# Moving the low part of the second half of h for tiles 3 to 7 from the Vector engine to GpSimd, with a new semaphore and reworked waits

A Trainium2 kernel in raw Bass, reviewed for correctness before it was run.

## The reference

~~~python
import jax, jax.numpy as jnp
from jax import lax
import numpy as np
D_MODEL = 1024
BATCH = 1
SEQ = 1024
DEPTH = 1
HEAD_DIM = 64
N_HEADS = 8
N_KV_HEADS = 2
GQA_GROUP = N_HEADS // N_KV_HEADS
ATTN_WIDTH = N_HEADS * HEAD_DIM
KV_WIDTH = N_KV_HEADS * HEAD_DIM
POOL_WIDTH = D_MODEL // 2
POOL_WINDOWS = (2, 4, 8, 16)
N_POOL_GROUPS = len(POOL_WINDOWS)
POOL_GROUP_DIM = POOL_WIDTH // N_POOL_GROUPS
MAX_POOL_WINDOW = max(POOL_WINDOWS)
IN_WIDTH = ATTN_WIDTH + 2 * KV_WIDTH + POOL_WIDTH
MIX_WIDTH = ATTN_WIDTH + POOL_WIDTH
WINDOW = 128
BLOCK = 128
ROT_DIM = HEAD_DIM // 4
ROPE_THETA = 500000.0
D_FF = 4 * D_MODEL
N_MOD = 6
EPS = 1e-6
MAX_START = 1024
kernel_name = "hybrid_swa_sink_pool_adaln_block"
def rms_norm(x, g):
    xf = x.astype(jnp.float32)
    y = xf * lax.rsqrt(jnp.mean(xf * xf, axis=-1, keepdims=True) + EPS)
    return (y * g.astype(jnp.float32)).astype(x.dtype)
def apply_partial_rope(x, cos, sin):
    half = ROT_DIM // 2
    x1 = x[..., :half]
    x2 = x[..., half:ROT_DIM]
    cos = cos.astype(x.dtype)
    sin = sin.astype(x.dtype)
    return jnp.concatenate([x1 * cos - x2 * sin, x2 * cos + x1 * sin, x[..., ROT_DIM:]], axis=-1)
def band_mask(n_blocks):
    n = jnp.arange(n_blocks)[:, None, None]
    i = jnp.arange(BLOCK)[None, :, None]
    j = jnp.arange(2 * BLOCK)[None, None, :]
    qpos = n * BLOCK + i
    kpos = (n - 1) * BLOCK + j
    return (kpos <= qpos) & (qpos - kpos < WINDOW) & (kpos >= 0)
def sliding_window_sink_attention(q, k, v, sinks):
    B, S = q.shape[0], q.shape[1]
    nb = S // BLOCK
    qb = q.reshape(B, nb, BLOCK, N_KV_HEADS, GQA_GROUP, HEAD_DIM)
    kb = k.reshape(B, nb, BLOCK, N_KV_HEADS, HEAD_DIM)
    vb = v.reshape(B, nb, BLOCK, N_KV_HEADS, HEAD_DIM)
    pad = ((0, 0), (1, 0), (0, 0), (0, 0), (0, 0))
    k_band = jnp.concatenate([jnp.pad(kb[:, :-1], pad), kb], axis=2)
    v_band = jnp.concatenate([jnp.pad(vb[:, :-1], pad), vb], axis=2)
    scores = jnp.einsum('bnqhgd,bnkhd->bnhgqk', qb, k_band).astype(jnp.float32)
    scores = scores * (HEAD_DIM ** -0.5)
    mask = band_mask(nb)[None, :, None, None]
    scores = jnp.where(mask, scores, jnp.float32(-1e30))
    sink = jnp.broadcast_to(sinks.astype(jnp.float32).reshape(1, 1, N_KV_HEADS, GQA_GROUP, 1, 1),
                            scores.shape[:-1] + (1,))
    probs = jax.nn.softmax(jnp.concatenate([scores, sink], axis=-1), axis=-1)[..., :-1]
    out = jnp.einsum('bnhgqk,bnkhd->bnqhgd', probs.astype(v.dtype), v_band)
    return out.reshape(B, S, ATTN_WIDTH)
def multiscale_pool(u):
    S = u.shape[1]
    uf = u.astype(jnp.float32)
    cs = jnp.cumsum(uf, axis=1)
    cs_pad = jnp.pad(cs, ((0, 0), (MAX_POOL_WINDOW, 0), (0, 0), (0, 0)))
    t = jnp.arange(S)
    means = []
    for g, w in enumerate(POOL_WINDOWS):
        win_sum = cs[:, :, g] - cs_pad[:, MAX_POOL_WINDOW - w:MAX_POOL_WINDOW - w + S, g]
        count = jnp.minimum(t + 1, w).astype(jnp.float32)[None, :, None]
        means.append(win_sum / count)
    mean = jnp.stack(means, axis=2)
    return (mean - uf).astype(u.dtype)
def setup_inputs(seed: int = 0) -> dict:
    key = jax.random.key(seed)
    ks = jax.random.split(key, 20)
    f32 = jnp.float32
    nrm = lambda k, shape, s: jax.random.normal(k, shape, f32) * s
    x = nrm(ks[0], (BATCH, SEQ, D_MODEL), 1.0)
    c = nrm(ks[1], (BATCH, D_MODEL), 1.0)
    start = jax.random.randint(ks[2], (BATCH, 1), 0, MAX_START, dtype=jnp.int32)
    positions = (start + jnp.arange(SEQ, dtype=jnp.int32)[None, :]).astype(jnp.int32)
    return {
        "x": x,
        "c": c,
        "positions": positions,
        "w_ada": nrm(ks[3], (DEPTH, D_MODEL, N_MOD * D_MODEL), 0.5 * D_MODEL ** -0.5),
        "b_ada": nrm(ks[4], (DEPTH, N_MOD * D_MODEL), 0.01),
        "norm1_g": 1.0 + nrm(ks[5], (DEPTH, D_MODEL), 0.05),
        "w_in": nrm(ks[6], (DEPTH, D_MODEL, IN_WIDTH), D_MODEL ** -0.5),
        "q_norm_g": 1.0 + nrm(ks[7], (DEPTH, HEAD_DIM), 0.05),
        "k_norm_g": 1.0 + nrm(ks[8], (DEPTH, HEAD_DIM), 0.05),
        "attn_sinks": nrm(ks[9], (DEPTH, N_HEADS), 0.5),
        "pool_w": nrm(ks[10], (DEPTH, N_POOL_GROUPS, POOL_GROUP_DIM, POOL_GROUP_DIM), POOL_GROUP_DIM ** -0.5),
        "pool_scale": 1.0 + nrm(ks[11], (DEPTH, POOL_WIDTH), 0.1),
        "w_o": nrm(ks[12], (DEPTH, MIX_WIDTH, D_MODEL), MIX_WIDTH ** -0.5),
        "norm2_g": 1.0 + nrm(ks[13], (DEPTH, D_MODEL), 0.05),
        "w_mlp_in": nrm(ks[14], (DEPTH, D_MODEL, D_FF), D_MODEL ** -0.5),
        "w_mlp_out": nrm(ks[15], (DEPTH, D_FF, D_MODEL), D_FF ** -0.5),
    }
def reference(x, c, positions, w_ada, b_ada, norm1_g, w_in, q_norm_g, k_norm_g, attn_sinks,
              pool_w, pool_scale, w_o, norm2_g, w_mlp_in, w_mlp_out):
    B, S, D = x.shape
    inv_freq = ROPE_THETA ** (-jnp.arange(0, ROT_DIM, 2, dtype=jnp.float32) / ROT_DIM)
    ang = positions.astype(jnp.float32)[..., None] * inv_freq
    cos, sin = jnp.cos(ang), jnp.sin(ang)
    cos_q, sin_q = cos[:, :, None, None, :], sin[:, :, None, None, :]
    cos_k, sin_k = cos[:, :, None, :], sin[:, :, None, :]
    c_act = jax.nn.silu(c)
    h_res = x
    for l in range(DEPTH):
        mod = (c_act @ w_ada[l] + b_ada[l])[:, None, :]
        sh1, sc1, g1, sh2, sc2, g2 = jnp.split(mod, N_MOD, axis=-1)
        h = rms_norm(h_res, norm1_g[l]) * (1.0 + sc1) + sh1
        proj = h @ w_in[l]
        q = proj[..., :ATTN_WIDTH].reshape(B, S, N_KV_HEADS, GQA_GROUP, HEAD_DIM)
        k = proj[..., ATTN_WIDTH:ATTN_WIDTH + KV_WIDTH].reshape(B, S, N_KV_HEADS, HEAD_DIM)
        v = proj[..., ATTN_WIDTH + KV_WIDTH:ATTN_WIDTH + 2 * KV_WIDTH].reshape(B, S, N_KV_HEADS, HEAD_DIM)
        u = proj[..., ATTN_WIDTH + 2 * KV_WIDTH:].reshape(B, S, N_POOL_GROUPS, POOL_GROUP_DIM)
        q = apply_partial_rope(rms_norm(q, q_norm_g[l]), cos_q, sin_q)
        k = apply_partial_rope(rms_norm(k, k_norm_g[l]), cos_k, sin_k)
        attn_out = sliding_window_sink_attention(q, k, v, attn_sinks[l])
        pooled = multiscale_pool(u)
        pool_out = jnp.einsum('bsgc,gcd->bsgd', pooled, pool_w[l])
        pool_out = pool_out.reshape(B, S, POOL_WIDTH) * pool_scale[l]
        mixed = jnp.concatenate([attn_out, pool_out], axis=-1) @ w_o[l]
        h_res = h_res + g1 * mixed
        h2 = rms_norm(h_res, norm2_g[l]) * (1.0 + sc2) + sh2
        ff = jnp.square(jax.nn.relu(h2 @ w_mlp_in[l])) @ w_mlp_out[l]
        h_res = h_res + g2 * ff
    return h_res
_drawn_inputs = setup_inputs
def setup_inputs(seed=0):
    import zlib
    import numpy as np
    out = dict(_drawn_inputs(seed))
    spreads = {}
    factors = {'b_ada': 3.505,
     'norm1_g': 5.162,
     'q_norm_g': 8.0,
     'k_norm_g': 8.0,
     'attn_sinks': 200.0,
     'pool_scale': 2.726,
     'norm2_g': 7.256}
    for name, (base, spread) in spreads.items():
        noise = np.random.default_rng([zlib.crc32(name.encode()), seed]).standard_normal(out[name].shape)
        drawn = base * np.exp(spread * noise) if base else spread * noise
        out[name] = __import__('jax').numpy.asarray(drawn.astype(out[name].dtype))
    for name, factor in factors.items():
        out[name] = (out[name] * factor).astype(out[name].dtype)
    return out
~~~

## The kernel before

This version passed the check below.

Parts that the change does not touch are left out, as marked.

~~~python
from contextlib import ExitStack
import concourse.bass as bass
import numpy as np
from concourse import mybir
P = 128
F32 = mybir.dt.float32
F32R = mybir.dt.float32r
BF16 = mybir.dt.bfloat16
I32 = mybir.dt.int32
ALU = mybir.AluOpType
ACT = mybir.ActivationFunctionType
AX_X = mybir.AxisListType.X
HEAD_DIM = 64
POOL_WINDOWS = (2, 4, 8, 16)
ROT_DIM = HEAD_DIM // 4
HALF = ROT_DIM // 2
ROPE_THETA = 500000.0
EPS = 1e-6
MAX_WINDOW = max(POOL_WINDOWS)
MASKED = -1e30
FB = 256
RING = 4
# ... lines 23 to 26 left out
ROUND_MAGIC = 12582912.0
PI_LIMIT = 3.1415925
# ... lines 29 to 33 left out
def build(nc, x, c, positions, w_ada, b_ada, norm1_g, w_in, q_norm_g, k_norm_g, attn_sinks,
          pool_w, pool_scale, w_o, norm2_g, w_mlp_in, w_mlp_out, out):
    S, D = x.shape[1], x.shape[2]
    IN = w_in.shape[2]
    FF = w_mlp_in.shape[2]
    NH = attn_sinks.shape[1]
    PW = pool_scale.shape[1]
    AW = NH * HEAD_DIM
    KVW = (IN - AW - PW) // 2
    NKV = KVW // HEAD_DIM
    G = NH // NKV
    NP = pool_w.shape[1]
    NT = S // P
    KD = D // P
    NBLK = FF // FB
    NK = KD // 2
    HS = S // 2
    BAND = P + MAX_WINDOW
    NHD = NH + 2 * NKV
    QKV = AW + 2 * KVW
    SCALE = HEAD_DIM ** -0.5
# ... lines 55 to 62 left out
    with ExitStack() as ctx:
        def sem(name):
            return ctx.enter_context(nc.semaphore(name))
        def sb(name, shape, dt=F32):
            return ctx.enter_context(nc.sbuf_tensor(name, shape, dt))
        KB = 1024
        def over(name, shape, at, dt=F32):
            with ExitStack() as hold:
                if at:
                    hold.enter_context(nc.sbuf_tensor(name + "_below", [P, at // 4], F32))
                return hold.enter_context(nc.sbuf_tensor(name, shape, dt))
# ... lines 74 to 96 left out
        AT_SLOTS, AT_RAW, AT_ACC, AT_R, AT_H, AT_TOP = 0, 32 * KB, 48 * KB, 52 * KB, 132 * KB, 196 * KB
# ... lines 98 to 100 left out
        with ExitStack() as mix_ctx:
            mix_ctx.enter_context(nc.sbuf_tensor("below_mix", [P, AT_R // 4], F32))
            def mb(name, shape, dt=F32):
                return mix_ctx.enter_context(nc.sbuf_tensor(name, shape, dt))
            wih = mb("w_in_hi", [P, KD, IN], F32R)
            wil = mb("w_in_lo", [P, KD, IN], F32R)
            xh = mb("xh", [P, 2, D])
            hTh = mb("hT_hi", [P, KD, P], F32R)
            hTl = mb("hT_lo", [P, KD, P], F32R)
            qkn = mb("qkn", [P, NHD, HEAD_DIM])
            squares = mb("squares", [P, D])
# ... lines 112 to 140 left out
        TF = over("t_sums", [P, 3, NK, HS], AT_SLOTS)
        TL = over("t_sums_lo", [P, 3, NK, HS], AT_SLOTS, F32R)
        TH = over("t_sums_hi", [P, 3, NK, HS], AT_R + 36 * KB, F32R)
# ... lines 144 to 159 left out
        act_scr = nc.dram_tensor("act_scratch", [7, NBLK, P, HS], F32, kind="Internal").ap()
        x2_scr = nc.dram_tensor("x2_scratch", [NT, P, D], F32, kind="Internal").ap()
        psum = ctx.enter_context(nc.psum_tensor("psum", [P, 8, 512], F32))
# ... lines 163 to 171 left out
        EARLY = len(stream)
        WIDE = RING + NT
# ... lines 174 to 178 left out
        place = {piece: n for n, piece in enumerate(stream)}
        assert EARLY % WIDE == RING and (len(stream) - EARLY) % RING == 0
        EARLY_USE = EARLY // WIDE + 1
        MLP_USE = EARLY_USE + (len(stream) - 4 - EARLY) // RING
        WO_POOL, WO_DVE = (0, 5, 6), (1, 2, 3, 4, 7)
        JOB_LOADS = (4, 4, 4, 3, 4, 4, 1, 0)
# ... lines 185 to 199 left out
        cols_ready = sem("cols_ready")
        exp_c = sem("exp_c")
        angles_ready = sem("angles_ready")
        trig_ready = sem("trig_ready")
        consts_made = sem("consts_made")
        poolw_ready = sem("poolw_ready")
        posf_ready = sem("posf_ready")
        mask_ready = sem("mask_ready")
        mod_summed = sem("mod_summed")
        job_summed = sem("job_summed")
        g1_in = sem("g1_in")
        mod_turned = sem("mod_turned")
        sc1_turned = sem("sc1_turned")
        mod_taken = sem("mod_taken")
        a1_ready = sem("a1_ready")
        wu_hi, wu_lo = sem("wu_hi"), sem("wu_lo")
        wqkv_hi, wqkv_lo = sem("wqkv_hi"), sem("wqkv_lo")
        wo_hi = sem("wo_hi")
        wo_lo_pool, wo_lo_dve = sem("wo_lo_pool"), sem("wo_lo_dve")
        x_squared, x_root, x_scaled = sem("x_squared"), sem("x_root"), sem("x_scaled")
        x_turned = sem("x_turned")
        h_half, h_hi, h_lo = [sem("h_half0"), sem("h_half1")], sem("h_hi"), sem("h_lo")
        u_done, u_kept = sem("u_done"), sem("u_kept")
        band_done, pooled_kept, pout_done, pout_kept = sem("band_done"), sem("pooled_kept"), sem("pout_done"), sem("pout_kept")
        carry_added, carry_kept = sem("carry_added"), sem("carry_kept")
        q_done, kv_done = sem("q_done"), sem("kv_done")
        q_squared, kv_squared, qk_sums, qk_root = sem("q_squared"), sem("kv_squared"), sem("qk_sums"), sem("qk_root")
        q_gained, k_normed, qk_roped = sem("q_gained"), sem("k_normed"), sem("qk_roped")
        qk_turned, qk_hi, qk_lo = sem("qk_turned"), sem("qk_hi"), sem("qk_lo")
        v_hi, v_lo = sem("v_hi"), sem("v_lo")
        scored, max_ready, exped, den_ready, normed = (sem("scored"), sem("max_ready"), sem("exped"),
                                                       sem("den_ready"), sem("normed"))
        p_turned, pT_hi, pT_lo, pv_done, attn_kept = (sem("p_turned"), sem("pT_hi_ready"), sem("pT_lo_ready"),
                                                      sem("pv_done"), sem("attn_kept"))
        attn_shifted = sem("attn_shifted")
        mix_hi, mix_lo = sem("mix_hi"), sem("mix_lo")
        wo_used = sem("wo_used")
        x2_gated = sem("x2_gated")
        x2_ready, x2_squared, x2_root, x2_scaled = sem("x2_ready"), sem("x2_squared"), sem("x2_root"), sem("x2_scaled")
        x2_turned, h2_hi, h2_lo, h2_lo_last = sem("x2_turned"), sem("h2_hi"), sem("h2_lo"), sem("h2_lo_last")
        h2_half = [sem("h2_half0"), sem("h2_half1")]
        g2_in = sem("g2_in")
        act_relu, act_kept = sem("act_relu"), sem("act_kept")
# ... lines 243 to 255 left out
        out_quad = [sem("out_quad0"), sem("out_quad1"), sem("out_quad2")]
        own = {e: sem(f"own_{e}") for e in ("act", "dve", "pool")}
        block = ctx.enter_context(nc.Block())
        def hT(t):
            return (hT1[:, 0, :, :], hT1[:, 1, :, :]) if t == 1 else (hTh, hTl)
        def rq(t):
            return rqs[:, NHD_ROOTS * (t % 3):NHD_ROOTS * (t % 3) + NHD_ROOTS]
        def xT_banks(t):
            return banks({0: 6, 1: 4, 2: 4}.get(t, 1))
        def attn_bank(i, kv):
            return bank(7) if kv == 0 and i < NT - 2 else bank(0)
        def p_blocks(i, kv, blk=None):
            if blk is None:
                blk = 0 if i == 0 else 1
            return (kv if i == 0 else 2 * (2 * i + kv) - 2) + blk + 1
        NHD_ROOTS = NH + NKV
        QUADS = ("A11", "A22", "A12", "S1", "S3", "S2", "S4")
        QUAD_OF = {"P1": "A11", "P2": "A12", "P3": "S4", "P4": "A22", "P5": "S1", "P6": "S2", "P7": "S3"}
        HEAD = 2
        HEAD_HI = ((0, "A11"), (0, "A12"), (0, "A21"), (0, "A22"), (1, "A11"), (1, "A21"), (1, "A12"), (1, "A22"))
        HEAD_SUMS = ((0, "C11"), (0, "C21"), (1, "C11"), (1, "C21"), "B12", (0, "C12"), (0, "C22"), (1, "C12"), (1, "C22"))
        HEAD_OUT = tuple((b, c_) for b in range(2) for c_ in ("C11", "C21", "C12", "C22"))
        HEAD_BANK = {(0, "C11"): 0, (0, "C21"): 6, (1, "C11"): 7, (1, "C21"): 4, (0, "C12"): 1, (0, "C22"): 2,
                     (1, "C12"): 3, (1, "C22"): 5}
        HEAD_QUAD = {"C11": "A11", "C21": "A12", "C12": "S1", "C22": "A22"}
        UP_NEXT = ("P1", "P5", "P6", "P2", "P7", "P4", "P3")
        MIX = ("U2", "U3", "C22", "C21", "C12", "S3", "S1", "S2", "S4")
        SQUARES = ("A22", "A12", "A21")
        W1_SUMS = ("S1", "S2", "S3", "S4")
        DOWN = ("P1", "P6", "P2", "P7", "P5", "P4", "P3")
        W2_LOADS = {"P1": ("B11",), "P6": ("B22", "B12", "B11"), "P2": ("B21",), "P7": (), "P5": ("B12", "B11"),
                    "P4": ("B11", "B21"), "P3": ("B22",)}
        STEPS = len(DOWN) * NBLK
        LAST = 4
        Y_STEPS = ([("U2", j) for j in range(4)] + [(n, j) for j in range(4) for n in ("Y11g", "Y11")]
# ... lines 291 to 293 left out
        Y_COUNT = {what: n + 1 for n, what in enumerate(Y_STEPS)}
        def head_op(b, quad):
            if b == 0 and quad in ("A11", "A12"):
                return w1head[:, int(quad[2]) - 1, :, :, :]
            return w1op[:, {(0, "A21"): 8, (0, "A22"): 3, (1, "A11"): 4, (1, "A12"): 5, (1, "A21"): 6,
# ... lines 299 to 301 left out
        def head_out(b, c_):
            return HEAD_OUT.index((b, c_)) + 1
        def head_lo_made(eng, b, quad):
            if b == 0 and quad in ("A11", "A12"):
                eng.wait_ge(head_lo_pool, int(quad[2]))
            else:
                eng.wait_ge(head_lo_dve, HEAD_HI.index((b, quad)) - 1)
        def up_count(b, name):
            return 7 * (b - HEAD) + UP_NEXT.index(name) + 1
        def mix_count(b, name):
            return len(MIX) * (b - HEAD) + MIX.index(name) + 1
        def quad_kept(eng, b, name):
            eng.wait_ge(act_kept, len(SQUARES) * (b - HEAD) + SQUARES.index(name) + 1)
        def kept_count(b):
            return b - HEAD + 1
        def w1_slot(b, name):
            quad = QUAD_OF[name]
            return {"A11": 4 * (b % 2), "A12": 4 * (b % 2) + 1, "S1": 2, "S2": 3, "S3": 6, "A22": 7, "S4": 8}[quad]
        def w1_landed(eng, b, j):
            eng.wait_ge(raw_in[2 * (b % 2) + j], 16 * (MLP_USE + 1 + b // 2))
        def w1_quad(b, quad):
            piece = [raw[:, 2 * (b % 2) + j, :].rearrange("p (k n) -> p k n", k=NK) for j in range(2)]
# ... lines 324 to 329 left out
        def x2T_bank(i, h):
            return bank(5 if h == 1 and i >= 3 else 3)
        def step_name(n):
            return DOWN[n // NBLK]
        def raw2_landed(eng, n):
            loads = sum(1 + len(W2_LOADS[step_name(m)]) for m in range(n % RAWS2, n + 1, RAWS2))
            eng.wait_ge(raw2_in[n % RAWS2], 16 * loads)
        def w2_summed_by(eng, n):
            if step_name(n) in ("P6", "P5", "P4", "P3"):
                eng.wait_ge(w2_summed, sum(step_name(m) in ("P6", "P5", "P4", "P3") for m in range(n + 1)))
        POOL_STEPS = (0, 2, 4)
        def op2_made(eng, n):
            if n in POOL_STEPS:
                eng.wait_ge(op2_lo_pool, POOL_STEPS.index(n) + 1)
            else:
                eng.wait_ge(op2_lo_dve, n + 1 - sum(m < n for m in POOL_STEPS))
        class Chain:
            def __init__(self, eng, s, base=0):
                self.eng, self.s, self.n, self.base = eng, s, 0, base
            def step(self, ins):
                ins.then_inc(self.s, 1)
                self.n += 1
            def wait(self):
                self.eng.wait_ge(self.s, self.base + self.n)
        def x2_part(i):
            return 0 if i < 4 else 1 if i < 7 else 2
        def landed(eng, piece):
            n = place[piece]
            buf, use, _ = buffer_of(n)
            eng.wait_ge(raw_in[buf], 16 * use)
            return piece_at(n)
        def wo_lo_made(eng, k):
            if k in WO_DVE:
                eng.wait_ge(wo_lo_dve, WO_DVE.index(k) + 1)
            else:
                eng.wait_ge(wo_lo_pool, WO_POOL.index(k) + 1)
        def freed(eng, n):
            before = buffer_of(n)[2]
            if before < 0:
                return
            kind, k = stream[before]
            if kind in ("sh1", "sc1"):
                eng.wait_ge(mod_summed, k + 1 + (KD if kind == "sc1" else 0) + (kind == "sc1" and k == KD - 1))
            elif kind in adaln_jobs:
                eng.wait_ge(job_summed, KD * adaln_jobs.index(kind) + k + 1)
            elif kind == "x":
                eng.wait_ge(x2_ready, k + 1)
            elif kind == "wo":
                wo_lo_made(eng, k)
            else:
                eng.wait_ge({"wu": wu_lo, "wqkv": wqkv_lo}[kind], k + 1)
        def source(kind, k):
            if kind == "wu":
                return win[:, 2 * k:2 * k + 2, QKV:IN]
            if kind == "wqkv":
                return win[:, k, 0:QKV]
            if kind == "wo":
                return wo[:, k, :]
# ... lines 388 to 395 left out
                return a.rearrange("p (k n) -> p k n", k=2)
            if kind == "wqkv":
                return a[:, 0:QKV]
            if kind == "w1":
                return a.rearrange("p (k n) -> p k n", k=4)
            return a
        rows = pr[:, 0, :, :].rearrange("p h n -> p (h n)")[:, 0:P]
        posi = pr[:, 1, :, :].rearrange("p h n -> p (h n)")[:, 0:P].bitcast(I32)
        scale_row = pr[:, 1, :, :].rearrange("p h n -> p (h n)")[:, 512:1024]
        cin = small[:, 192:200]
        acc_sc = squares[:, :]
        ang = pr[:, 0, :, :].rearrange("p h n -> p (h n)")[:, 2 * P:4 * P]
        ANG = NT * HALF
        @block.sync
        def _(sp):
            def load(n):
                kind, k = stream[n]
                freed(sp, n)
                sp.dma_start(target(kind, piece_at(n)), source(kind, k)).then_inc(raw_in[buffer_of(n)[0]], 16)
            def load_x(t):
                if t >= 2:
                    sp.wait_ge(h_lo, 2 * (t - 1))
                sp.dma_start(xh[:, t % 2, :], x_rows[t * P:(t + 1) * P, :]).then_inc(x_in[t % 2], 16)
            sp.dma_start(cin, c[0].rearrange("(p k) -> p k", k=KD)).then_inc(c_in, 16)
            first_job = place[("sh2", 0)]
            for n in range(first_job):
                load(n)
                if n == 7:
                    load_x(0)
                    load_x(1)
            load_x(2)
            sp.dma_start(scale_row, pool_scale.to_broadcast([P, PW])).then_inc(params_in, 16)
            sp.dma_start(poolw[:, :, :], pool_w[0].rearrange("g c d -> c g d")).then_inc(params_in, 16)
            sp.dma_start(gqk[:, 0, :], q_norm_g.to_broadcast([P, HEAD_DIM])).then_inc(params_in, 16)
            sp.dma_start(gqk[:, 1, :], k_norm_g.to_broadcast([P, HEAD_DIM])).then_inc(params_in, 16)
            sp.dma_start(sink, attn_sinks.to_broadcast([P, NH])).then_inc(params_in, 16)
            for t in range(NT):
                if 1 <= t and t + 2 < NT:
                    load_x(t + 2)
                for n in range(JOB_LOADS[t]):
                    load(first_job + sum(JOB_LOADS[:t]) + n)
            def keep_x2(i):
                sp.wait_ge(x2_ready, i + 1)
                sp.dma_start(x2_scr[i], slots[:, i, :]).then_inc(x2_kept[x2_part(i)], 16)
            for n in range(place[("wo", 0)], len(stream)):
# ... lines 441 to 444 left out
                load(n)
                if kind == "x" and k >= 4:
                    keep_x2(k - 4)
                if kind == "w1":
# ... lines 449 to 475 left out
            def store_quad(b, quad):
                if quad == "A11":
                    sp.wait_ge(c11_kept, kept_count(b))
                elif quad in SQUARES:
                    quad_kept(sp, b, quad)
                else:
# ... lines 482 to 512 left out
            for b in range(HEAD, NBLK):
                if b + 2 < NBLK:
                    load_w1(b + 2)
                elif b + 2 == NBLK:
                    load_step(0)
                else:
# ... lines 519 to 562 left out
        def _(act):
# ... lines 564 to 569 left out
            def square_x(t):
                act.wait_ge(x_in[t % 2], 16 * (t // 2 + 1))
                if t >= 1:
                    act.wait_ge(x_squared, t)
                nc.scalar.activation(junk, xh[:, t % 2, :], ACT.Square,
                                     accum_out=ssx[:, t:t + 1]).then_inc(x_squared, 1)
            def scale_x(t):
                act.wait_ge(x_root, t + 1)
                nc.scalar.activation(xh[:, t % 2, :], xh[:, t % 2, :], ACT.Copy,
                                     scale=rx[:, t:t + 1]).then_inc(x_scaled, 1)
            def make_h_half(t):
# ... lines 581 to 583 left out
                for k in range(NK, KD):
                    ins = nc.scalar.activation(xh[:, t % 2, k * P:(k + 1) * P], xT_banks(t)[:, k * P:(k + 1) * P],
                                               ACT.Identity, bias=b1[:, k:k + 1], scale=a1[:, k:k + 1])
                ins.then_inc(h_half[1], 1)
            def hi_h(t, h):
                if t >= 3:
                    act.wait_ge(kv_done, t)
                elif t == 2:
                    act.wait_ge(kv_done, 1)
                act.wait_ge(h_half[h], t + 1)
                nc.scalar.copy(hT(t)[0][:, 4 * h:4 * h + 4, :], xh[:, t % 2, 512 * h:512 * h + 512]
                               .rearrange("p (k n) -> p k n", n=P)).then_inc(h_hi, 1)
            def hi_wu(j):
                a = landed(act, ("wu", j))
# ... lines 598 to 955 left out
        def _(dve):
# ... lines 957 to 1031 left out
            def make_h(t, h):
# ... lines 1033 to 1036 left out
                for k in range(4 * h, 4 * h + 4):
                    ins = v.tensor_scalar(xh[:, t % 2, k * P:(k + 1) * P], xT_banks(t)[:, k * P:(k + 1) * P],
                                          a1[:, k:k + 1], b1[:, k:k + 1], ALU.mult, ALU.add)
                ins.then_inc(h_half[h], 1)
            def lo_h(t, h):
                dve.wait_ge(h_hi, 2 * t + h + 1)
                v.tensor_tensor(hT(t)[1][:, 4 * h:4 * h + 4, :],
                                xh[:, t % 2, 512 * h:512 * h + 512].rearrange("p (k n) -> p k n", n=P),
                                hT(t)[0][:, 4 * h:4 * h + 4, :].bitcast(F32), ALU.subtract).then_inc(h_lo, 1)
            def lo_wu(j):
                a = landed(dve, ("wu", j))
# ... lines 1048 to 1085 left out
            def maxes(i, kv):
# ... lines 1087 to 1090 left out
                if i >= 1:
                    dve.wait_ge(p_turned, 2 * (i - 1) + kv + 1)
                elif kv == 0:
                    dve.wait_ge(mask_ready, 1)
                for h in range(G):
# ... lines 1096 to 1185 left out
            add_carry(0)
            lo_h(2, 0)
            lo_h(2, 1)
            add_job_pieces(late_pieces[0])
            gain_q(1)
# ... lines 1191 to 1194 left out
            for t in range(2, NT):
# ... lines 1196 to 1212 left out
                    make_h(3, 1)
                    dens(0, 1)
                    lo_qk(1)
                else:
                    lo_qk(t - 1)
                    dens(t - 2, 1)
                    add_job_pieces(late_pieces[t])
                if 3 <= t and t + 1 < NT:
                    make_h(t + 1, 0)
                gain_q(t)
                lo_pT(t - 2, 0)
                if 3 <= t and t + 1 < NT:
                    make_h(t + 1, 1)
                sum_qk(t)
                if t == NT - 1:
                    lo_mix(0, 0)
                lo_pT(t - 2, 1)
                add_attn(t - 2, 0)
                if t + 1 < NT:
                    lo_h(t + 1, 0)
                add_carry(t)
                if t + 1 < NT:
                    lo_h(t + 1, 1)
                add_attn(t - 2, 1)
                if t == NT - 1:
                    lo_wo(1)
                norm_k(t)
                if t == 2:
                    add_job_pieces(late_pieces[2])
            def make_h2_half(i):
                dve.wait_ge(x2_turned, 2 * i + 1)
                for k in range(NK):
                    ins = v.tensor_scalar(h2F[:, i, 1, k, :], x2T_bank(i, 0)[:, k * P:(k + 1) * P],
                                          a2[:, k:k + 1], b2[:, k:k + 1], ALU.mult, ALU.add)
                ins.then_inc(h2_half[0], 1)
            def make_x2(i):
                dve.wait_ge(wo_used, 2 * i + 2)
                v.tensor_tensor(slots[:, i, :], banks(1 if i % 2 else 6), g1b[:, :], ALU.mult).then_inc(x2_gated, 1)
                a = landed(dve, ("x", i))
                dve.wait_ge(x2_gated, i + 1)
                v.tensor_tensor(slots[:, i, :], slots[:, i, :], a, ALU.add).then_inc(x2_ready, 1)
            def add_g2(k):
                if k == 0:
                    dve.wait_ge(mod_turned, 4)
# ... lines 1257 to 1400 left out
            def mix_block(b):
# ... lines 1402 to 1434 left out
                if b < HEAD + KD:
                    add_g2(b - HEAD)
                elif HEAD + KD + 1 <= b < HEAD + KD + 3:
                    keep_g2(b - HEAD - KD - 1, 3 if b % 2 else 7)
            def sum_step(n):
# ... lines 1440 to 1446 left out
                if name == "P6":
# ... lines 1448 to 1450 left out
                    v.tensor_tensor(r[:, 1, :], chain[:, f, :], r[:, 3, :], ALU.add).then_inc(w2_summed, 1)
                elif name == "P5":
                    v.tensor_tensor(r[:, 1, :], r[:, 1, :], r[:, 2, :], ALU.subtract).then_inc(w2_summed, 1)
                else:
# ... lines 1455 to 1467 left out
            def gather(n, j):
# ... lines 1469 to 1471 left out
                if name == "P6":
                    dve.wait_ge(y_first, j + 1)
                    v.tensor_tensor(yU[:, j, :], o, yR[:, j, :], ALU.add).then_inc(y_mixed, 1)
                elif name == "P2":
                    v.tensor_tensor(t, o, g2b[:, 0:HS], ALU.mult).then_inc(y_mixed, 1)
                    dve.wait_ge(xq_in[0], 64)
                    y_done("Y11g", j)
                    v.tensor_tensor(xq[:, 0, j, :], t, xq[:, 0, j, :], ALU.add).then_inc(y_mixed, 1)
                elif name == "P7":
                    v.tensor_tensor(yR[:, j, :], o, yR[:, j, :], ALU.add).then_inc(y_mixed, 1)
                elif name == "P5":
                    y_done("U3", j)
                    v.tensor_tensor(t, o, yR[:, j, :], ALU.add).then_inc(y_mixed, 1)
# ... lines 1485 to 1489 left out
                    v.tensor_tensor(xq[:, 1, j, :], t, xq[:, 1, j, :], ALU.add).then_inc(y_mixed, 1)
                elif name == "P4":
                    v.tensor_tensor(t, yR[:, j, :], o, ALU.subtract).then_inc(y_mixed, 1)
                    y_done("Y21s", j)
# ... lines 1494 to 1499 left out
            for n in range(STEPS):
                if n + 2 < STEPS:
                    sum_step(n + 2)
                if n > 1 and n not in POOL_STEPS:
                    lo_step(n)
                if n >= 2 * NBLK and n % NBLK in (4, 6, 8, 10):
                    gather(n // NBLK - 1, n % NBLK // 2 - 2)
            for j in range(4):
# ... lines 1508 to 1517 left out
        def _(pool):
            own_p = Chain(pool, own["pool"])
            g = nc.gpsimd
            own_p.step(g.memset(ident[:, :], 0.0))
# ... lines 1522 to 1524 left out
            own_p.step(g.memset(mhalf, -0.5))
            pool.wait_ge(ident_made, 2)
            own_p.step(g.memset(mask[:, 0:2 * P], 0.0))
            own_p.wait()
# ... lines 1529 to 1558 left out
            own_p.step(g.tensor_copy(small[:, 200:201], small[:, 164:165]))
            pool.wait_ge(own["pool"], own_p.n)
            g.tensor_copy(small[:, 201:202], small[:, 164:165]).then_inc(consts_made, 1)
            def normalise(i, kv):
                pool.wait_ge(den_ready, 2 * i + kv + 1)
                w = P if i == 0 else 2 * P
                r = slice(kv * G, kv * G + G)
                g.tensor_tensor(pr[:, kv, :, 0:w], pr[:, kv, :, 0:w], bcast(rden[:, r], 2, w), ALU.mult).then_inc(normed, 1)
            def root(dst, src, n, done):
                own_p.step(g.tensor_scalar(dst, src, 1.0 / n, EPS, ALU.mult, ALU.add))
                own_p.wait()
                g.tensor_tensor(dst, dst, mhalf[:, 0:dst.shape[1]], ALU.pow).then_inc(done, 1)
            def root_x(t):
                pool.wait_ge(x_squared, t + 1)
                root(rx[:, t:t + 1], ssx[:, t:t + 1], D, x_root)
            root_x(0)
            root_x(1)
            def lo_wo(k):
                pool.wait_ge(wo_hi, k + 1)
                g.tensor_tensor(wol[:, k, :], piece_at(place[("wo", k)]), woh[:, k, :].bitcast(F32),
                                ALU.subtract).then_inc(wo_lo_pool, 1)
            for t in range(NT):
                if t >= 2:
                    normalise(t - 2, 0)
                if t == 1:
                    root_x(3)
                elif 3 <= t and t + 1 < NT:
                    root_x(t + 1)
                if t >= 2:
                    normalise(t - 2, 1)
                pool.wait_ge(qk_sums, t + 1)
                if t >= 1:
                    pool.wait_ge(k_normed, t)
                root(rq(t), ssq, HEAD_DIM, qk_root)
                if t == 0:
                    root_x(2)
                    pool.wait_ge(params_in, 16 * 5)
                if t == NT - 1:
                    lo_wo(0)
                pool.wait_ge(k_normed, t + 1)
                if t == 0:
                    pool.wait_ge(trig_ready, 4)
                part = qkn[:, :, 0:ROT_DIM].rearrange("p h (a f) -> p h a f", a=2)
                for j in range(2):
                    own_p.step(g.tensor_tensor(rot[:, j, :, :, :], part, bcast(trig[:, t, 2 * j:2 * j + 2, :], 1, NHD),
                                               ALU.mult))
                own_p.wait()
                own_p.step(g.tensor_tensor(part[:, :, 0, :], rot[:, 0, :, 0, :], rot[:, 0, :, 1, :], ALU.subtract))
                g.tensor_tensor(part[:, :, 1, :], rot[:, 1, :, 0, :], rot[:, 1, :, 1, :], ALU.add).then_inc(qk_roped, 1)
                if t == 0:
                    pool.wait_ge(band_done, 1)
                    for i, w in enumerate(POOL_WINDOWS):
                        own_p.step(g.memset(band[:, i, 0:w], 1.0 / w))
# ... lines 1612 to 1617 left out
            def root_x2(i):
                pool.wait_ge(x2_squared, i + 1)
                root(r2[:, i:i + 1], ss2[:, i:i + 1], D, x2_root)
            def lo_h2(i, h):
                pool.wait_ge(h2_hi, 2 * i + h + 1)
                if i >= NK:
                    pool.wait_ge(t_made, 2 * (i - NK) + 2)
                g.tensor_tensor(h2T[:, i, 1, 4 * h:4 * h + 4, :], h2F[:, i, 1, 4 * h:4 * h + 4, :],
                                h2T[:, i, 0, 4 * h:4 * h + 4, :].bitcast(F32), ALU.subtract).then_inc(h2_lo, 1)
# ... lines 1627 to 1639 left out
            def sum_w1(b):
                for j in range(2):
                    w1_landed(pool, b, j)
                if b == HEAD:
                    pool.wait_ge(wo_used, 2 * NT)
                    pool.wait_ge(x2_turned, 2 * NT)
                else:
                    pool.wait_ge(w1_lo, 7 * kept_count(b - 1))
                q = {name: w1_quad(b, name) for name in ("A11", "A12", "A21", "A22", "S1", "S2", "S3", "S4")}
                g.tensor_tensor(q["S1"], q["A21"], q["A22"], ALU.add).then_inc(w1_summed, 1)
                pool.wait_ge(w1_summed, 4 * (b - HEAD) + 1)
                g.tensor_tensor(q["S2"], q["S1"], q["A11"], ALU.subtract).then_inc(w1_summed, 1)
                g.tensor_tensor(q["S3"], q["A11"], q["A21"], ALU.subtract).then_inc(w1_summed, 1)
                pool.wait_ge(w1_summed, 4 * (b - HEAD) + 3)
                g.tensor_tensor(q["S4"], q["A12"], q["S2"], ALU.subtract).then_inc(w1_summed, 1)
            def lo_w1(b, name):
                pool.wait_ge(w1_hi, up_count(b, name))
                o, quad = w1op[:, w1_slot(b, name), :, :, :], w1_quad(b, QUAD_OF[name])
                g.tensor_tensor(o[:, 1, :, :], quad, o[:, 0, :, :].bitcast(F32), ALU.subtract).then_inc(w1_lo, 1)
            def lo_step(n):
                pool.wait_ge(op2_hi, n + 1)
                o, r = op2[n % OPS2], raw2[n % RAWS2]
                if step_name(n) == "P7":
# ... lines 1663 to 1667 left out
            def lo_head(quad):
                pool.wait_ge(head_hi, HEAD_HI.index((0, quad)) + 1)
                o = head_op(0, quad)
                g.tensor_tensor(o[:, 1, :, :], w1_quad(0, quad), o[:, 0, :, :].bitcast(F32),
# ... lines 1672 to 1691 left out
        def _(pe):
            mm = nc.tensor.matmul
            def tr(o, i, rows_=P):
                return nc.tensor.transpose(o, i, ident[0:rows_, 0:rows_])
            def three(o, wh, wl, ah, al, first, last, adds=False):
                mm(o, wh, ah, start=first, stop=False, skip_group_check=adds)
                mm(o, wh, al, start=False, stop=False, skip_group_check=adds)
                return mm(o, wl, ah, start=False, stop=last, skip_group_check=adds)
            def turn_x(t):
                pe.wait_ge(x_scaled, t + 1)
                for k in range(KD):
                    ins = tr(xT_banks(t)[:, k * P:(k + 1) * P], xh[:, t % 2, k * P:(k + 1) * P])
                ins.then_inc(x_turned, 1)
            def keep_clock(n, at):
                for _ in range(n):
                    mm(psum[:, at, 0:P], ident[:, :], ident[:, :], start=True, stop=True)
            def turn_sums(o, sums):
                for k in range(o.shape[1] // P):
                    ins = tr(o[:, k * P:(k + 1) * P], sums[:, k * P:(k + 1) * P])
                return ins
            def project(o, a, b, t, u=False):
                for k in range(KD):
                    if u and k % 4 == 0:
                        pe.wait_ge(h_lo, 2 * t + k // 4 + 1)
                    if t == 0 and u:
                        pe.wait_ge(wu_lo, k // 2 + 1)
                    if t == 0 and not u:
                        pe.wait_ge(wqkv_lo, k + 1)
                    h, l = hT(t)
                    ins = three(o, h[:, k, :], l[:, k, :], wih[:, k, a:b], wil[:, k, a:b], k == 0, k == KD - 1)
                return ins
            def turn_p(i, kv):
                pe.wait_ge(normed, 2 * i + kv + 1)
                if kv:
                    pe.wait_ge(pT_lo, p_blocks(i, 0))
                else:
                    pe.wait_ge(max_ready, 2 * i + 2)
                for blk in range(1 if i == 0 else 2):
                    for h in range(G):
                        ins = tr(psum[:, 4 + blk, h * P:(h + 1) * P], pr[:, kv, h, blk * P:(blk + 1) * P])
                ins.then_inc(p_turned, 1)
            def attend(i, kv):
                pe.wait_ge(v_lo, i + 1)
                blocks = 1 if i == 0 else 2
                for blk in range(blocks):
# ... lines 1737 to 1743 left out
            def score(i, kv):
                if kv:
                    pe.wait_ge(max_ready, 2 * i + 1)
                elif i >= 1:
                    pe.wait_ge(pT_lo, p_blocks(i - 1, 1))
                else:
                    pe.wait_ge(h_half[1], 3)
                for h in range(G):
                    w = P if i == 0 else 2 * P
# ... lines 1753 to 1788 left out
            def pool_windows(t):
# ... lines 1790 to 1792 left out
                if t in (1, 2):
                    pe.wait_ge(qk_lo, t)
                elif t + 1 < NT:
                    pe.wait_ge(h_half[0], t + 2)
                    pe.wait_ge(h_half[1], t + 2)
                else:
                    pe.wait_ge(qk_lo, t)
# ... lines 1800 to 1836 left out
            for t in range(2, NT):
# ... lines 1838 to 1853 left out
                if t == 2:
                    for h in range(2):
                        pe.wait_ge(h_half[h], 4)
                    turn_qk(1)
                elif t + 1 < NT:
                    pe.wait_ge(qk_lo, t)
                    turn_x(t + 1)
# ... lines 1861 to 1872 left out
            def project_out(i, k):
                pair = 1 if i % 2 else 6
                if k == 0:
                    if i >= 2:
                        pe.wait_ge(x2_gated, i - 1)
                    elif i == 1:
                        pe.wait_ge(mod_taken, 4)
                    else:
# ... lines 1881 to 2038 left out
            def down_tile(n, j):
# ... lines 2040 to 2056 left out
                three(bank(first + j), o[:, 0, 0, cut], o[:, 1, 0, cut], o[:, 0, 1, :], o[:, 1, 1, :],
                      fresh and f == 0, f == NBLK - 1, not fresh).then_inc(tile_done, 1)
            for n in range(STEPS - LAST):
                for j in range(4):
# ... lines 2061 to 2064 left out
_INS = ["x", "c", "positions", "w_ada", "b_ada", "norm1_g", "w_in", "q_norm_g", "k_norm_g", "attn_sinks",
        "pool_w", "pool_scale", "w_o", "norm2_g", "w_mlp_in", "w_mlp_out"]
def kernel(**inputs):
# ... lines 2068 to 2071 left out
    for name in _INS:
        a = np.ascontiguousarray(inputs[name])
        arrays[f"in_{name}"] = a
        args.append(nc.dram_tensor(f"in_{name}", a.shape, mybir.dt.from_np(a.dtype), kind="ExternalInput").ap())
    shape = inputs["x"].shape
    result = nc.dram_tensor("out_0", shape, F32, kind="ExternalOutput").ap()
# ... lines 2078 to 2081 left out
~~~

## The change

The kernel splits the normalised, modulated tile h into a high part and a low part for multi-pass fp32r matmuls. In the steady loop the Vector engine made both halves of the low part. The change gives the second half (k = 4 to 7) of tiles 3 to 7 to GpSimd, which runs it after `normalise(t - 2, 1)`, to relieve the Vector engine. A semaphore `h_lo_pool` counts the GpSimd halves, and a helper `h_lo_made` turns a tile and half into the right wait for the PE and for the x loads.

~~~diff
--- before.py
+++ after.py
@@ -217,9 +217,9 @@
         wo_hi = sem("wo_hi")
         wo_lo_pool, wo_lo_dve = sem("wo_lo_pool"), sem("wo_lo_dve")
         x_squared, x_root, x_scaled = sem("x_squared"), sem("x_root"), sem("x_scaled")
         x_turned = sem("x_turned")
-        h_half, h_hi, h_lo = [sem("h_half0"), sem("h_half1")], sem("h_hi"), sem("h_lo")
+        h_half, h_hi, h_lo, h_lo_pool = [sem("h_half0"), sem("h_half1")], sem("h_hi"), sem("h_lo"), sem("h_lo_pool")
         u_done, u_kept = sem("u_done"), sem("u_kept")
         band_done, pooled_kept, pout_done, pout_kept = sem("band_done"), sem("pooled_kept"), sem("pout_done"), sem("pout_kept")
         carry_added, carry_kept = sem("carry_added"), sem("carry_kept")
         q_done, kv_done = sem("q_done"), sem("kv_done")
@@ -362,8 +362,15 @@
             if k in WO_DVE:
                 eng.wait_ge(wo_lo_dve, WO_DVE.index(k) + 1)
             else:
                 eng.wait_ge(wo_lo_pool, WO_POOL.index(k) + 1)
+        def h_lo_made(eng, t, h):
+            if t < 3:
+                eng.wait_ge(h_lo, 2 * t + h + 1)
+            elif h == 0:
+                eng.wait_ge(h_lo, 6 + t - 2)
+            else:
+                eng.wait_ge(h_lo_pool, t - 2)
         def freed(eng, n):
             before = buffer_of(n)[2]
             if before < 0:
                 return
@@ -413,9 +420,9 @@
                 freed(sp, n)
                 sp.dma_start(target(kind, piece_at(n)), source(kind, k)).then_inc(raw_in[buffer_of(n)[0]], 16)
             def load_x(t):
                 if t >= 2:
-                    sp.wait_ge(h_lo, 2 * (t - 1))
+                    h_lo_made(sp, t - 2, 1)
                 sp.dma_start(xh[:, t % 2, :], x_rows[t * P:(t + 1) * P, :]).then_inc(x_in[t % 2], 16)
             sp.dma_start(cin, c[0].rearrange("(p k) -> p k", k=KD)).then_inc(c_in, 16)
             first_job = place[("sh2", 0)]
             for n in range(first_job):
@@ -1230,10 +1237,8 @@
                 add_attn(t - 2, 0)
                 if t + 1 < NT:
                     lo_h(t + 1, 0)
                 add_carry(t)
-                if t + 1 < NT:
-                    lo_h(t + 1, 1)
                 add_attn(t - 2, 1)
                 if t == NT - 1:
                     lo_wo(1)
                 norm_k(t)
@@ -1585,8 +1590,12 @@
                 elif 3 <= t and t + 1 < NT:
                     root_x(t + 1)
                 if t >= 2:
                     normalise(t - 2, 1)
+                if 2 <= t and t + 1 < NT:
+                    pool.wait_ge(h_hi, 2 * t + 4)
+                    g.tensor_tensor(hTl[:, 4:KD, :], xh[:, (t + 1) % 2, 512:D].rearrange("p (k n) -> p k n", n=P),
+                                    hTh[:, 4:KD, :].bitcast(F32), ALU.subtract).then_inc(h_lo_pool, 1)
                 pool.wait_ge(qk_sums, t + 1)
                 if t >= 1:
                     pool.wait_ge(k_normed, t)
                 root(rq(t), ssq, HEAD_DIM, qk_root)
@@ -1711,9 +1720,9 @@
                 return ins
             def project(o, a, b, t, u=False):
                 for k in range(KD):
                     if u and k % 4 == 0:
-                        pe.wait_ge(h_lo, 2 * t + k // 4 + 1)
+                        h_lo_made(pe, t, k // 4)
                     if t == 0 and u:
                         pe.wait_ge(wu_lo, k // 2 + 1)
                     if t == 0 and not u:
                         pe.wait_ge(wqkv_lo, k + 1)
~~~

## The check

The check is the build for the chip, then a run in the instruction-level simulator with its race detector on. The run must end, and the outputs must be finite and agree with the reference within bounds. The ways it can end:

A. it passes
B. a data race: two accesses to the same memory (SBUF, PSUM or DRAM) that nothing orders, a PSUM bank conflict among them
C. a semaphore race: a wait that different increments can meet, or an increment or clear that is not ordered with a wait and can change what the wait sees
D. deadlock or hang: instructions wait on each other for ever, whether the build finds the cycle, the simulator stops, or the run times out
E. NaN or inf turns up in an output or on the way
F. wrong values: finite, but they differ from the reference by more than the check allows
G. a read of memory that was never written or still holds another tile's data, or an access out of bounds
H. the build refuses the kernel: no space, an operand or instruction that the hardware rules do not allow, or a check of the builder such as low-precision accumulation
I. the chip stops the program with an error

## The review, before the run

**Counts.** DVE still makes both halves of tiles 0 to 2, so `h_lo` reaches 6. It then makes one half per tile for tiles 3 to 7, giving 7 to 11. `6 + t - 2` gives 7 for t=3 and 11 for t=7, which matches. GpSimd runs for `2 <= t and t + 1 < NT`, so t=2..6 makes tiles 3..7 and `h_lo_pool` reaches 1..5. `t - 2` matches.

**PE reads of hTl.** `project` calls `h_lo_made(pe, t, k // 4)` at k=0 and k=4, so both halves are awaited, one on each semaphore. The q and kv projections follow in PE order. Safe.

**GpSimd write of hTl[:, 4:KD].** The earlier reader is the projection of tile t. `hi_h(t+1, ·)` on ACT waits `kv_done >= t+1` before it raises `h_hi`, and GpSimd waits `h_hi >= 2t+4`. That value is exactly tile t+1 with both halves. The write is ordered after the old reads, and the inputs `xh` and `hTh` are ready through the same chain.

**Operands.** `xh[:, (t + 1) % 2, 512:D]` is 4×128 after the rearrange, matching `hTl[:, 4:KD, :]`. Tiles from 3 on use hTh/hTl, not hT1. All operands are in SBUF, and GpSimd already does the same fp32r subtraction in `lo_wo` and `lo_h2`. The arithmetic is unchanged.

**Deadlock.** GpSimd now waits for `h_hi` of tile t+1 before `qk_sums`. That needs `make_h(t+1, ·)`, which DVE issues before `sum_qk(t)`, and kv of tile t on PE. Before the change, DVE waited for the same `h_hi` ahead of `norm_k(t)`, so `h_hi` cannot need `norm_k(t)`. An ACT dependency on `qk_root(t)` in hidden lines is unlikely, because roots sit in a three-deep ring and scale older tiles.

**Reuse of xh.** This is the place that deserves the least trust. `load_x(t)` overwrites the whole row `xh[:, t % 2, :]`, all 1024 columns. It used to wait `h_lo >= 2 * (t - 1)`. One in-order counter then covered both DVE halves of tile t-2, because half 1 followed half 0.

The new line is `h_lo_made(sp, t - 2, 1)`. For t-2 >= 3 that waits only for `h_lo_pool`, which is GpSimd's half. DVE's `lo_h(t-2, 0)` still reads `xh[:, t % 2, 0:512]`, and it signals only `h_lo`.

- `load_x(5)` waits `h_lo_pool >= 1` and writes xh[:, 1, :], while `lo_h(3, 0)` reads xh[:, 1, 0:512] and would set `h_lo` to 7.
- `load_x(6)` waits `h_lo_pool >= 2`, against `lo_h(4, 0)` on row 0.
- `load_x(7)` waits `h_lo_pool >= 3`, against `lo_h(5, 0)` on row 1.

One way for an indirect order is through GpSimd. Before its subtraction at t=2, GpSimd has waited for `den_ready` (`dens(0, 1)`, issued before `lo_h(3, 0)` on DVE), `k_normed >= 2` (an earlier iteration) and `h_hi >= 8`. None of these follows `lo_h(3, 0)`. DVE still has `gain_q`, both `lo_pT`, `sum_qk` and `add_attn(0, 0)` between `dens(0, 1)` and that read, so GpSimd can well get ahead.

ACT's `hi_h(3, 1)` could not depend on DVE work after the old `lo_h(3, 1)`, or the earlier version would have hung. Only `add_carry(t)` lies between the two halves, and nothing shown makes ACT wait for it there.

SP's own earlier waits before `load_x(5)` include `h_lo >= 6` for `load_x(4)`. The job loads so far wait on weight splits or early job sums. None names `h_lo >= 7`, and whether one of these job sums follows `lo_h(3, 0)` on DVE is not worked out here.

The engines are separate instruction streams ordered only by semaphores (the Trainium skill, "Trainium Architecture — The Big Picture"). The DMA write and the DVE read of columns 0 to 511 are therefore likely unordered in at least one of these pairs, a write-after-read race. Waiting for both `h_lo_made(sp, t - 2, 0)` and `h_lo_made(sp, t - 2, 1)` would close it.

Chances: A 7%, B 86%, C 1%, D 3%, E 0.5%, F 1.5%, G 0.5%, H 0.4%, I 0.1%.

Forecast: B

## The result

The version failed with a data race.

~~~text
RaceCondition: Single-core race (core 0)
WRITE(xh) without proper synchronization with prior op READ(xh) which is DVE instruction #211, but this WRITE is only synchronized with DVE instructions through #205. The current op is SDMA packets on HWDGE queue of SP (qSPDynamicHW) engines 0,1,2,3,4,5,6,7,8,9,10,11,12,13,14,15 (#55 on engine 0).
Prior Instruction I-3208 : DVE TensorTensor wait:S[h_hi]>=9 out=[dt.float32r@hT_lo_set:[[1024, 128], [1, 512]]] in=[dt.float32@xh_set:[[2048, 128], [1, 512]], dt.float32@hT_hi_set:[[1024, 128], [1, 512]]] op=AluOpType.subtract  update:S[h_lo]++1
Current Instruction I-143 :  SP DMACopy wait:S[h_lo_pool]>=2 out=[dt.float32@xh_set:[[2048, 128], [1, 1024]]] in=[dt.float32@in_x_set+786432:[[1024, 128], [1, 1024]]] queue=qSPDynamicHW mode=Copy oob_is_err=True cce_op=AluOpType.bypass single_packet=False ant_dge_precooked=True  update:S[x_in0]+=16
~~~

## The repair

A later version passed the same check. Against the failing version:

~~~diff
--- before.py
+++ after.py
@@ -415,18 +415,19 @@
         ANG = NT * HALF
         @block.sync
         def _(sp):
             def load(n):
                 kind, k = stream[n]
                 freed(sp, n)
                 sp.dma_start(target(kind, piece_at(n)), source(kind, k)).then_inc(raw_in[buffer_of(n)[0]], 16)
             def load_x(t):
                 if t >= 2:
+                    h_lo_made(sp, t - 2, 0)
                     h_lo_made(sp, t - 2, 1)
                 sp.dma_start(xh[:, t % 2, :], x_rows[t * P:(t + 1) * P, :]).then_inc(x_in[t % 2], 16)
             sp.dma_start(cin, c[0].rearrange("(p k) -> p k", k=KD)).then_inc(c_in, 16)
             first_job = place[("sh2", 0)]
             for n in range(first_job):
                 load(n)
                 if n == 7:
                     load_x(0)
                     load_x(1)
~~~

## Why

**The fault.** `load_x(t)` overwrites the whole row `xh[:, t % 2, :]`, 1024 columns. Two readers must be finished first: the low halves of tile t-2 over columns 0:512 and over columns 512:1024.

Before the change, DVE made both halves in order and signalled both on `h_lo`. `sp.wait_ge(h_lo, 2 * (t - 1))` named the second half and covered the first through DVE program order. The change gave the second half of tiles 3 to 7 to GpSimd and replaced that wait with `h_lo_made(sp, t - 2, 1)`. From tile 3 on, this waits only on `h_lo_pool`. Nothing in `load_x` then makes SP wait for `lo_h(t - 2, 0)` on DVE.

**The message, decoded.**
- The prior read waits `h_hi >= 9`. `lo_h` waits `2 * t + h + 1`, so t = 4 and h = 0. This is `lo_h(4, 0)`, issued in DVE's trip t = 3. It reads 512 columns of the row of tile 4, `xh[:, 0, :]`.
- The write comes from `in_x` at element 786432 = 6 × 128 × 1024, which is tile 6. It waits `h_lo_pool >= 2`, and `h_lo_made(sp, 4, 1)` gives 4 - 2 = 2. It increments `x_in0`, row 0. This is `load_x(6)`, and it writes all 1024 columns of the same row.

**Why nothing orders them.** GpSimd makes the second `h_lo_pool` increment in its trip t = 3, after waiting `h_hi >= 2 * 3 + 4 = 10`. That wait reaches back through ACT's `hi_h(4, 1)` to `h_half[1]`, which DVE's `make_h(4, 1)` raises.

In DVE's trip t = 3, `sum_qk(3)`, `lo_pT(1, 1)` and `add_attn(1, 0)` come after `make_h(4, 1)` and before `lo_h(4, 0)`. On the lines shown, GpSimd's wait can therefore be met while the read is still ahead on DVE. The tool says the same in numbers: the DMA is ordered after DVE instructions through #205, and the read is #211. That #205 is the last instruction of `make_h(4, 1)` fits this but cannot be counted out, because those bodies are left out.

**The repair.** One line is added, `h_lo_made(sp, t - 2, 0)`, and it is the whole repair. For t = 6 it waits `h_lo >= 6 + 4 - 2 = 8`. `h_lo` is 6 after tiles 0 to 2, 7 after `lo_h(3, 0)` and 8 after `lo_h(4, 0)`, so 8 means that this read has completed.

The same line covers `load_x(5)` with `h_lo >= 7` and `load_x(7)` with `h_lo >= 9`. For t = 2 to 4 it adds nothing, since the next line waits for the higher value of the same counter. This is a cure, because the DMA now waits for the actual reader. The later version passed the same check. The PE waits, the GpSimd subtraction and the `h_lo_made` formulas were left as they were.

**Not settled.** The run reports only `load_x(6)`. `load_x(5)` and `load_x(7)` follow the same pattern, but the report does not show whether they were unordered too. `load_x(5)` comes earlier in SP's code and was not the one named; some wait in the left-out lines may have ordered it in that run.

## On a chip

It could do harm on a chip: if the DMA lands first, `lo_h(4, 0)` subtracts the high part from raw x of tile 6, and the low part used by tile 4's projections is silently wrong. This rests on the code and on the Trainium skill's "Trainium Architecture — The Big Picture", which has engines synchronising only through semaphores and calls unsynced access to the same memory a real hazard. No run shows how often the DMA would win.

## The review in hindsight

The review was right, and the deciding step was comparing the extent of the write with what the new wait covers: "For t-2 >= 3 that waits only for `h_lo_pool`, which is GpSimd's half." It noted that `load_x` overwrites all 1024 columns and that the old counter covered half 0 only through DVE order. Its second listed pair, `load_x(6)` with `h_lo_pool >= 2` against `lo_h(4, 0)` on row 0, is exactly the one reported. The fix it proposed is the one that passed.

One weakness: the search for an indirect order was worked out only for `load_x(5)`, where it leaned on left-out lines, and the report did not name that pair. The visible chain for `load_x(6)`, from `h_hi >= 10` back to `make_h(4, 1)` ahead of `lo_h(4, 0)`, was not written out; it too passes through left-out ACT lines, and the tool message is what confirms it.

## What to carry to other kernels

When work that one engine did in order is split over two engines, a wait for the last piece no longer implies the earlier pieces by program order alone. Go through every waiter on the old counter, including the DMA that reuses the buffer, and compare the bytes it overwrites with the readers its new wait names. A consumer that already waits for each half separately, as the PE does here, can stay right while the buffer's refill goes wrong.
